# A change to a kernel

A Trainium2 kernel in raw Bass. Each change is traced through the code before it is run; then its result is given, and at the end why.

## The inputs

From the reference program:

~~~python
D_MODEL = 1024
BATCH = 1
SEQ = 256
DEPTH = 2
N_EVEN = (DEPTH + 1) // 2
N_ODD = DEPTH // 2
RMS_EPS = 1e-6
A_HEADS = 8
A_KV_HEADS = 2
A_HEAD_DIM = 64
A_WINDOW = 128
B_HEADS = 4
B_KEY_DIM = 64
B_VAL_DIM = 128
B_GATE_RANK = 16
B_GATE_TAU = 16.0
B_CHUNK = 64
C_HEADS = 8
C_HEAD_DIM = 128
C_BLOCK = 256
C_TOPK = 3
C_ROW_BLOCK = 128
REL_BUCKETS = 32
REL_MAX_DIST = 128
REL_HEADS = 8
MOE_GROUPS = 4
MOE_EXPERTS_PER_GROUP = 8
MOE_EXPERTS = MOE_GROUPS * MOE_EXPERTS_PER_GROUP
MOE_TOPK = 2
MOE_HIDDEN = 512
MOE_ROW_BLOCK = 128
EVEN_SPLITS = (A_HEADS * A_HEAD_DIM, A_KV_HEADS * A_HEAD_DIM, A_KV_HEADS * A_HEAD_DIM,
               B_HEADS * B_KEY_DIM, B_HEADS * B_KEY_DIM, B_HEADS * B_VAL_DIM,
               B_HEADS * B_VAL_DIM, B_GATE_RANK)
EVEN_IN = sum(EVEN_SPLITS)
EVEN_MIX = A_HEADS * A_HEAD_DIM + B_HEADS * B_VAL_DIM
ODD_MIX = C_HEADS * C_HEAD_DIM
DEPTH_2 = 1
NSA_HEADS = 8
NSA_KV_GROUPS = 2
NSA_HEAD_DIM = 64
CMP_LEN = 32
CMP_STRIDE = 16
def setup_inputs(seed=0):
    out = dict(first_inputs(seed))
    for name, value in second_inputs(seed + 1).items():
        if name != "x":
            out[name + "_2"] = value
    return out
def setup_inputs(seed=0):
    import zlib
    import numpy as np
    out = dict(_drawn_inputs(seed))
    spreads = {}
    factors = {'a_q_norm': 3.801,
     'a_k_norm': 2.677,
     'a_sinks': 3.364,
     'c_q_norm': 8.0,
     'c_k_norm': 5.949,
     'moe_b_group': 4.232,
     'moe_b_expert': 3.59,
     'attn_norm_2': 5.194,
     'cmp_pos_2': 28.352,
     'hg_norm_2': 32.728,
     'ffn_norm_2': 11.629,
     'b_grp_2': 9.439,
     'b_rtr_2': 35.191,
     'final_norm_2': 26.838}
    for name, (base, spread) in spreads.items():
        noise = np.random.default_rng([zlib.crc32(name.encode()), seed]).standard_normal(out[name].shape)
        drawn = base * np.exp(spread * noise) if base else spread * noise
        out[name] = jnp.asarray(drawn.astype(out[name].dtype))
    for name, factor in factors.items():
        out[name] = (out[name] * factor).astype(out[name].dtype)
    return out
~~~

## The kernel

This version passes the check below. Parts that the changes do not touch are left out, as marked.

~~~python
import math
import concourse.bass as bass
from concourse import mybir
F32 = mybir.dt.float32
I32 = mybir.dt.int32
ALU = mybir.AluOpType
ACT = mybir.ActivationFunctionType
AX = mybir.AxisListType
P = 128
TOK = 256
TILES = TOK // P
D = 1024
DC = D // P
E = 32
FF = 512
GROUPS = 4
PER_GROUP = 8
BLOCK = 64
SEATS = BLOCK // TILES
PICKS = 2 * P
# ... lines 21 to 29 left out
LEVELS = (32, 16, 8, 4, 2, 1)
ROPE_DIM = 16
ROPE_THETA = 500000.0
CMP_LEN, CMP_STRIDE = 32, 16
N_CMP = (TOK - CMP_LEN) // CMP_STRIDE + 1
# ... lines 35 to 38 left out
    def sem(self, name):
        self.sems.append(self.nc.alloc_semaphore(name=f"{self.name}_{name}"))
        return self.sems[-1]
# ... lines 42 to 47 left out
class Chain:
    def __init__(self, eng, sem):
        self.eng, self.sem, self.n = eng, sem, 0
    def __call__(self, ins):
        self.n += 1
        ins.then_inc(self.sem, 1)
        self.eng.wait_ge(self.sem, self.n)
# ... lines 55 to 60 stand in the diff
                       (mem["rt"][:, :, GROUPS:], w_rtr.rearrange("(p c) n -> p c n", p=P)),
                       (mem["rb"][:, 0:GROUPS], b_grp.partition_broadcast(P)),
# ... lines 63 to 82 stand in the diff
    def prefetch(self, sp):
        self.load_router(sp)
        for u in range(2):
            self.load_up(sp, u, u, 0)
            self.load_down(sp, u, u, 0)
def expert_stage(nc, stage, experts, x, h, hT, gate1, scale2, shift2, gate2, norm_w, consts, mem, ps, x_banks, turn_banks, following=None, store=None,
                 opens=False):
    sem = stage.sem
    rt, rb = mem["rt"], mem["rb"]
    ident, tri, ones, iota, order = (consts[k] for k in ("ident", "tri", "ones", "iota", "order"))
    small = mem["small"]
    slots, comb, nsteps, starts = mem["slots"], mem["comb"], mem["nsteps"], mem["starts"]
    selw, sorted_x = mem["selw"], mem["sorted_x"]
# ... lines 96 to 105 stand in the diff
    bank_acc, bank_H, bank_T, bank_G, bank_Y = ps[0:4], ps[4], ps[5], ps[6], ps[7]
    rt_landed, w1_landed, w3_landed, w2_landed = experts.rt_landed, experts.w1_landed, experts.w3_landed, experts.w2_landed
    out_made, x_kept, squared, root_asked, root_done, root_ready, rows_ready = (
        sem(n) for n in ("out_made", "x_kept", "squared", "root_asked", "root_done", "root_ready", "rows_ready"))
    x_turned, xT_act, xT_dve, weights_ready, offset_done = (sem(n) for n in ("x_turned", "xT_act", "xT_dve", "weights_ready", "offset"))
    logits_done, picked, placed, counted, steps_ready = sem("logits"), sem("picked"), sem("placed"), sem("counted"), sem("steps")
    exp_done, exp_asked = sem("exp_done"), sem("exp_asked")
    sel_built, selw_built, gathered, sorted_act, sorted_dve = (sem(n) for n in ("sel_built", "selw_built", "gathered", "sorted_act", "sorted_dve"))
    starts_ready, xw_ready, first_dve = sem("starts"), sem("xw"), sem("first_dve")
    sel_turned, selT_copied = sem("sel_turned"), sem("selT_copied")
    w1_used, up_done, silu_done, hm_ready, turned, hT_copied = (
        sem("w1_used"), sem("up"), sem("silu"), sem("hm"), sem("turned"), sem("hT_copied"))
    down_done, dve_step = sem("down"), sem("dve_step")
    y_copied = [sem("y_act"), sem("y_dve")] if gate2 is None else [sem("y_gated")]
    scattered = [sem(f"scattered{b}") for b in range(4)]
    if store is not None:
        end_ready, stored = sem("end_ready"), sem("stored")
    if store is not None or opens:
# ... lines 124 to 129 left out
    RANK, FIRST, COUNT = (bank_T[:, i * TILES * E:(i + 1) * TILES * E] for i in range(3))
    PLACE, OFFSET = bank_Y[:, 0:TILES * E], bank_T[:, 0:NR]
    HALF = FF // 2
# ... lines 133 to 139 stand in the diff
    PAIRS = E // 2
    def steps(eng):
        return eng.value_load(nsteps[0:1, 0:1], min_val=1, max_val=ROUNDS)
    def wait_sorted(eng, n):
        eng.wait_ge((sorted_act, sorted_dve)[n % 2], n // 2 + 1)
    def sync(sp, loads=None):
        sp.wait_ge(out_made, 4)
# ... lines 147 to 166 stand in the diff
                refill(0, off)
            with sp.Fori(1, E // 6) as k:
                for off in range(6):
                    refill(k, off)
# ... lines 171 to 180 stand in the diff
        if following is not None:
            for n, freed in zip(range(following.AHEAD), (w1_used, up_done, down_done)):
                sp.wait_ge(freed, rounds * E)
                following.load(sp, n)
        if store is not None:
            sp.wait_ge(xw_ready, rounds * E + 1)
            loads(sp)
            for t in range(TILES):
                for c in range(2):
                    cols = slice(c * 512, (c + 1) * 512)
# ... lines 191 to 195 left out
        for half in range(2):
# ... lines 197 to 199 left out
    def tensor(pe):
# ... lines 201 to 211 left out
        for b in range(4):
            nc.tensor.matmul(bank_acc[b][:, :], ident[:, :], x[:, b // 2, (b % 2) * 512:(b % 2) * 512 + 512], start=True, stop=True)
# ... lines 214 to 217 left out
        m.then_inc(placed, 1)
# ... lines 219 to 222 left out
        for n, (t, c) in enumerate(GATHERS):
            if c == 0:
                pe.wait_ge(rows_ready, t + 1)
                pe.wait_ge(sel_built, t + 1)
# ... lines 227 to 247 stand in the diff
                m = nc.tensor.transpose(HT[:, c, :], hm[:, c::2], ident[:, :])
            m.then_inc(turned, 1)
        def down(e, slot, nth, fresh=False):
            pe.wait_ge(hT_copied, e + 1)
            if not fresh:
                for c in y_copied:
                    pe.wait_ge(c, e)
            pe.wait_ge(w2_landed[slot], nth * 16)
            for k in range(4):
                for half in range(2):
                    m = nc.tensor.matmul(bank_Y[64 * half:64 * half + 64, :],
                                         hTs[:, k % 2, (k // 2) * 64:(k // 2) * 64 + 64],
                                         experts.slots[slot][2][:, k, half * 512:half * 512 + 512],
                                         start=(k == 0), stop=(k == 3), skip_group_check=True)
# ... lines 262 to 277 stand in the diff
        rounds = steps(pe)
        with pe.Fori(0, rounds) as r:
# ... lines 280 to 333 stand in the diff
        return place(xw[:, 0, c, t * SEATS:(t + 1) * SEATS], XG[n % len(XG)][:, 0:SEATS], c)
    def all_columns(n, place):
        t, c = GATHERS[n]
        return place(sorted_x[:, c, t, 0:PICKS], XG[n % len(XG)], c)
    def first_window(eng_copy, t, chunks):
        return eng_copy(xw[:, 0, 0:chunks, t * SEATS:(t + 1) * SEATS], sorted_x[:, 0:chunks, t, 0:SEATS])
    def scalar(act):
# ... lines 341 to 344 left out
        def root(t):
            act.wait_ge(root_asked, t + 1)
            nc.scalar.activation(rs[:, t:t + 1], total[:, t:t + 1], ACT.Sqrt, scale=1.0 / D).then_inc(root_done, 1)
# ... lines 348 to 350 left out
        def scale_rows(t):
            act.wait_ge(root_ready, t + 1)
            nc.scalar.activation(h[:, t, :].rearrange("q (c p) -> q c p", c=DC), x[:, t, :].rearrange("q (p c) -> q c p", c=DC), ACT.Copy,
                                 scale=rs[:, t:t + 1]).then_inc(rows_ready, 1)
# ... lines 355 to 372 left out
        for n in range(0, len(GATHERS), 2):
            act.wait_ge(gathered, n + 1)
# ... lines 375 to 381 left out
        act.wait_ge(sorted_act, len(GATHERS) // 2)
        act.wait_ge(sorted_dve, len(GATHERS) // 2)
        act.wait_ge(starts_ready, 1)
        act.wait_ge(steps_ready, 1)
        rounds = steps(act)
# ... lines 387 to 391 left out
        with act.Fori(0, rounds) as r:
            def hidden(e, u, first=False):
                act.wait_ge(up_done, e + 1)
                if not first:
                    act.wait_ge(hm_ready, e)
                nc.scalar.activation(sil, H1[u], ACT.Silu).then_inc(silu_done, 1)
            def result(e, u):
                if gate2 is None:
                    act.wait_ge(down_done, e + 1)
                    copy_y(nc.scalar.copy, u, 0).then_inc(y_copied[0], 1)
# ... lines 402 to 407 left out
            with act.Fori(1, PAIRS - 1) as i:
# ... lines 409 to 415 left out
            hidden(r * E + (E - 1), 1)
            window(0, r * E + E)
# ... lines 418 to 424 stand in the diff
            act.wait_ge(end_asked, t + 1)
            nc.scalar.activation(rs[:, t:t + 1], total[:, t:t + 1], ACT.Sqrt, scale=1.0 / D).then_inc(end_root, 1)
        if opens:
# ... lines 428 to 435 left out
            nc.scalar.activation(h[:, 1, 512:], bank_acc[3], ACT.Copy, scale=rs[:, 1:2])
        elif store is None:
            for b in (1, 3):
                finished(b, rounds, act, nc.scalar.copy)
        else:
# ... lines 441 to 447 stand in the diff
                nc.scalar.activation(rs[:, t:t + 1], total[:, t:t + 1], ACT.Sqrt, scale=1.0 / D).then_inc(end_root, 1)
    def prepare(dve, link):
        dve.wait_ge(norm_w.landed, 16 * norm_w.marked)
        if scale2 is not None:
# ... lines 452 to 454 left out
        nc.vector.memset(floor, D * EPS)
        link(nc.vector.tensor_tensor(turned_rows, turned_rows, eye, ALU.mult))
        link(nc.vector.tensor_reduce(wT, turned_rows, AX.X, ALU.add))
        if shift2 is not None:
# ... lines 459 to 468 left out
    def vector(dve):
        link = Chain(dve, dve_step)
# ... lines 471 to 495 left out
        ask(1)
        keep_turned(1)
# ... lines 498 to 504 stand in the diff
            dve.wait_ge(offset_done, 1)
            link(nc.vector.tensor_tensor(rb, OFFSET, rb, ALU.add))
# ... lines 507 to 527 left out
        orders = order[:, 0:E].unsqueeze(1).to_broadcast([P, TILES, E])
# ... lines 529 to 541 left out
        link(nc.vector.tensor_tensor(oh2, keyed, bc(key2, E), ALU.is_equal))
        dve.sem_inc(picked, 1)
        nc.vector.tensor_tensor(gdiff, gl, bc(gmax, GROUPS), ALU.subtract)
# ... lines 545 to 555 stand in the diff
        seats = small[:, 3:5, :]
        dve.wait_ge(placed, 1)
        link(nc.vector.tensor_tensor(seats, picks, PLACE.unsqueeze(1).to_broadcast([P, 2, TILES * E]), ALU.mult))
        link(nc.vector.tensor_reduce(places, seats.rearrange("p k (t n) -> p (k t) n", t=TILES), AX.X, ALU.add))
        for t in range(TILES):
            link(nc.vector.tensor_scalar(sel[t], iota[:, 0:PICKS], places[:, t:t + 1], None, ALU.is_equal))
            nc.vector.scalar_tensor_tensor(sel[t], iota[:, 0:PICKS], places[:, TILES + t:TILES + t + 1], sel[t],
                                           ALU.is_equal, ALU.add).then_inc(sel_built, 1)
        def normed(out, rows, c):
            if shift2 is None:
                return nc.vector.tensor_scalar(out, rows, wT[:, c:c + 1], None, ALU.mult)
            return nc.vector.tensor_scalar(out, rows, wT[:, c:c + 1], shT[:, c:c + 1], ALU.mult, ALU.add)
        def keep_sorted(n):
            dve.wait_ge(gathered, n + 1)
# ... lines 570 to 592 left out
        base = by_tile(small[:, 3, :])
        link(nc.vector.tensor_tensor(keyed, oh1, oh2, ALU.add))
        link(nc.vector.scalar_tensor_tensor(base, by_tile(RANK), 1000.0, keyed, ALU.add, ALU.mult))
        for k in range(ROUNDS):
            m = nc.vector.tensor_scalar(slots[:, :, k * E:(k + 1) * E], base, 1000.0 + SEATS * k, None, ALU.subtract)
# ... lines 598 to 605 left out
        nc.vector.tensor_tensor(oh1, oh1, bc(w_b, E), ALU.mult)
        link(nc.vector.tensor_tensor(oh2, oh2, bc(w_a, E), ALU.mult))
        for k in range(ROUNDS):
# ... lines 609 to 614 stand in the diff
                q = r * PAIRS + i
                for u in range(2):
                    e = r * E + i * 2 + u
                    dve.wait_ge(silu_done, e + 1)
# ... lines 619 to 625 stand in the diff
                    dve.wait_ge(down_done, e + 1)
# ... lines 627 to 634 stand in the diff
                link(nc.vector.scalar_tensor_tensor(total[:, t:t + 1], halves[:, t, 0:1], halves[:, t, 1:2], floor, ALU.add, ALU.add))
                dve.sem_inc(end_asked, 1)
            def invert_end(t):
# ... lines 638 to 641 left out
            nc.vector.tensor_copy(x[:, 0, 0:512], bank_acc[0])
            ask_end(0)
            link(nc.vector.tensor_copy(x[:, 0, 512:], bank_acc[1]))
# ... lines 645 to 666 left out
        for landed in w1_landed:
# ... lines 668 to 678 left out
def host_constants():
# ... lines 680 to 686 left out
    c["iota"] = np.tile(np.arange(PICKS, dtype=f), (P, 1))
# ... lines 688 to 701 left out
    half = ROPE_DIM // 2
# ... lines 703 to 719 left out
        self.t, self.words, self.at = nc.alloc_sbuf_tensor("arena", [P, words], F32), words, 0
# ... lines 721 to 737 left out
MB = 512
class Modulation:
# ... lines 740 to 745 left out
    def slots(arena, n):
        return arena.take([n, DC, MB]), arena.take([n, MB], parts=1)
    def load(self, sp, slots, u, col, landed):
        cols = bass.ds(col, MB)
        sp.dma_start(slots[0][:, u], self.wv[:, :, cols]).then_inc(landed, 16)
        sp.dma_start(slots[1][:, u], self.b[:, cols]).then_inc(landed, 16)
    def accumulate(self, eng, slots, u, out, step, done):
        nc, wt = self.nc, slots[0][:, u]
        for k in range(DC):
            if k == 0:
                m = nc.vector.tensor_scalar(out, wt[:, 0, :], self.ccol[:, 0:1], None, ALU.mult)
            else:
                eng.wait_ge(step, done + k)
                m = nc.vector.scalar_tensor_tensor(out, wt[:, k, :], self.ccol[:, k:k + 1], out, ALU.mult, ALU.add)
            m.then_inc(step, 1)
        eng.wait_ge(step, done + DC)
        nc.vector.tensor_tensor(out[0:1, :], out[0:1, :], slots[1][:, u], ALU.add).then_inc(step, 1)
    def finisher(self, stage, blocks, banks, consts, to=None):
# ... lines 764 to 782 left out
class NormWeight:
    def __init__(self, stage, tile, sums):
        self.tile, self.landed, self.n, self.marked = tile, stage.sem("norm_w"), 0, 0
# ... lines 786 to 789 left out
    def fetch(self, sp, w_row, mark=False):
# ... lines 791 to 794 left out
    def wait(self, eng):
        eng.wait_ge(self.landed, 16 * self.n)
def start_stage(nc, c_vec, ccol, m, x, h, hT, x_dram, early, hot_dram, rel_bias, norm_sums, first_norm, blocks, first_items, arena, misc, banks,
                consts, quads):
    stage = Stage(nc, "start")
    sem = stage.sem
    mark = arena.at
    ident = consts["ident"]
    ORDER = (2, 0, 3, 1)
    HC, ROWS = DC // 2, 3 * DC
    slots = arena.take([len(ORDER), DC, MB])
    arena.at = misc
    part = arena.take([2, MB])
    hot, rb = arena.take([2, SKEW], parts=REL_BUCKETS + 1), arena.take([HEADS], parts=REL_BUCKETS + 1)
    crep, rows, cols = arena.take([DC, 32]), arena.take([P], parts=ROWS), arena.take([2, 3, DC])
    paired = arena.take([HEADS], parts=REL_BUCKETS + 1)
    assert arena.at <= misc + 5 * D
    arena.at = misc + 5 * D
# ... lines 813 to 817 left out
    landed = [sem(f"w{n}") for n in range(len(ORDER))]
    c_landed, c_ready, c_spread, early_landed, x_landed, rows_landed = (
        sem(n) for n in ("c", "silu", "c_spread", "early", "x", "rows"))
    masked, heads_paired, made, kept_act, kept_dve = (sem(n) for n in ("masked", "heads_paired", "made", "kept_act", "kept_dve"))
    rows_turned, summed, parted, column_made, column_kept = (
        sem(n) for n in ("rows_turned", "summed", "parted", "column_made", "column_kept"))
    squared, root_asked, root_done, scaled, x_turned, step = (sem(n) for n in ("sq", "ask", "root", "scaled", "x_turned", "dve"))
    with nc.Block() as block:
# ... lines 826 to 829 left out
        def _(sp):
            def load_block(n):
                sp.dma_start(slots[:, n], m.wv[:, :, ORDER[n] * MB:ORDER[n] * MB + MB]).then_inc(landed[n], 16)
# ... lines 833 to 835 left out
            sp.dma_start(rows[0:2 * DC], m.b[:, 0:2 * D].rearrange("o (r q) -> (o r) q", q=P)).then_inc(rows_landed, 16)
# ... lines 837 to 842 left out
        def _(pe):
# ... lines 844 to 862 left out
            pe.wait_ge(early_landed, 16 * (len(early) + 3))
# ... lines 864 to 886 left out
        def _(dve):
# ... lines 888 to 905 left out
            dve.wait_ge(early_landed, 16 * (len(early) + 3))
# ... lines 907 to 928 left out
        def _(act):
# ... lines 930 to 937 left out
            def partial(n):
# ... lines 939 to 941 left out
                nc.scalar.copy(part[:, n % 2], banks[n % 2]).then_inc(parted, 1)
# ... lines 943 to 961 left out
    arena.at = mark
    return stage, table
class SkewedBias:
# ... lines 965 to 967 left out
        self.kept, self.landed = [stage.sem(f"skew_kept{i}") for i in range(2)], [stage.sem(f"bias_landed{i}") for i in range(2)]
    def store(self, eng, table, i):
        eng.dma_start(self.scratch[i], table[:, i].unsqueeze(1).to_broadcast([HEADS, self.COPIES, SKEW])).then_inc(self.kept[i], 16)
    def wait_kept(self, eng, i):
        eng.wait_ge(self.kept[i], 16)
# ... lines 973 to 977 left out
    def wait(self, eng, i):
        eng.wait_ge(self.landed[i], 16 * P // self.COPIES)
def norm_stage(nc, tag, x, out, norm_w, scale, shift, outT=None, ident=None, banks=None, store=None,
               loads=None, ready_too=None, chunked=False):
    stage = Stage(nc, tag)
    sem = stage.sem
    w, ss, rs = norm_w.tile, norm_w.sums[:, 0], norm_w.sums[:, 1]
    squared, root_asked, root_done, step, ready, turned = (sem(n) for n in ("sq", "ask", "root", "dve", "ready", "turned"))
    kept = sem("kept")
    HC = DC // 2
    def part(ap, half):
# ... lines 989 to 991 left out
    def placed(ap, half):
# ... lines 993 to 1052 left out
def turn_stage(nc, tag, jobs, ident, banks):
    stage = Stage(nc, tag)
    sem = stage.sem
    pairs = [(src, w, i, min(2, n - i), dst) for src, w, n, dst in jobs for i in range(0, n, 2)]
    turned, copied = sem("turned"), [sem("copied_dve"), sem("copied_act")]
    with nc.Block() as block:
        @block.tensor
        def _(pe):
            for j, (src, w, i, m, dst) in enumerate(pairs):
                if j >= 8:
                    pe.wait_ge(copied[j % 2], (j - 8) // 2 + 1)
                for k in range(m):
                    for t in range(TILES):
                        last = nc.tensor.transpose(banks[j % 8][0:w, k * TOK + t * P:k * TOK + (t + 1) * P],
                                                   src[:, t, (i + k) * w:(i + k + 1) * w], ident[:, :])
                last.then_inc(turned, 1)
# ... lines 1069 to 1082 left out
class Columns:
    def __init__(self, nc, tag, w, kc, width, arena, at=None, slots=2):
        self.stage, self.w, self.kc, self.width, self.slots = Stage(nc, tag), w, kc, width, slots
        self.N = w.shape[1] // width
        self.wt = arena.take([slots, kc, width]) if at is None else arena.view([slots, kc, width], at, P)
        self.landed = [self.stage.sem(f"w{u}") for u in range(slots)]
    def load(self, sp, b, u):
        src = self.w[:, bass.ds(b * self.width, self.width)]
# ... lines 1091 to 1094 left out
def project_stage(nc, columns, inT, out, arena, banks, gate=None, add=False, ahead=None, tmp=None, side=None, first=None):
    stage = columns.stage
    sem = stage.sem
    mark = arena.at
    wt, width, kc, N = columns.wt, columns.width, columns.kc, columns.N
    landed, row_done, copied, step = columns.landed, sem("row"), [sem("copied0"), sem("copied1")], sem("dve")
# ... lines 1101 to 1113 left out
    with nc.Block() as block:
# ... lines 1115 to 1154 left out
        def _(dve):
# ... lines 1156 to 1164 left out
            else:
                dve.sem_inc(copied[1], 2)
                def body(b, i, u):
                    dve.wait_ge(row_done, i * 2 + (u + 1))
                    for t in range(TILES):
# ... lines 1170 to 1174 left out
                        else:
                            nc.vector.tensor_tensor(tmp[:, t], src, at(gate, t, b), ALU.mult).then_inc(step, 1)
# ... lines 1177 to 1180 left out
    arena.at = mark
def project_beside_stage(nc, columns, inT, out, arena, banks, modulation, blocks):
    stage = columns.stage
    sem = stage.sem
    mark = arena.at
    wt, width, kc, N, SLOTS = columns.wt, columns.width, columns.kc, columns.N, columns.slots
    landed, row_done, copied = columns.landed, sem("row"), [sem("copied0"), sem("copied1")]
# ... lines 1188 to 1235 left out
    arena.at = mark
def head_norm_stage(nc, tag, jobs, arena, finish=None, loads=None, gated=None):
    stage = Stage(nc, tag)
    sem = stage.sem
# ... lines 1240 to 1245 left out
    landed, root_asked, root_done, step = sem("w"), sem("ask"), sem("root"), sem("dve")
# ... lines 1247 to 1296 left out
    arena.at = mark
def attend_stage(nc, tag, jobs, ident, arena, psum, side=None, bias_wait=None):
    stage = Stage(nc, tag)
    sem = stage.sem
# ... lines 1301 to 1308 left out
    scores, scaled, maxed, probs, turned, pt_copied, outs, written, step, astep = (sem(n) for n in names)
# ... lines 1310 to 1427 left out
    arena.at = mark
GLA_HEADS, GLA_K, GLA_V, GLA_RANK = 4, 64, 128, 16
HG_HEADS, HG_K, HG_V = 4, 128, 128
def decay_stage(nc, tag, abT, up, brow, landed, g, consts, arena, banks):
    stage = Stage(nc, tag)
    sem = stage.sem
# ... lines 1434 to 1436 left out
    made, absolute, logged, step, astep = (sem(n) for n in ("z", "abs", "log", "dve", "act"))
# ... lines 1438 to 1463 left out
    arena.at = mark
def gla_stage(nc, tag, g, qT, kT, k, v, out, consts, arena, psum, banks):
    stage = Stage(nc, tag)
    sem = stage.sem
# ... lines 1468 to 1474 left out
    sums, exps, decayed, attn, masked, upd, states, outs, step = (
        sem(n) for n in ("sums", "exps", "decayed", "attn", "masked", "upd", "states", "outs", "dve"))
    Bs, Rs = banks[0][:, :].rearrange("p (f n) -> p f n", f=FC), banks[1][:, :].rearrange("p (t n) -> p t n", t=TILES)
    def U(c, rows, f):
        at = (c // 2) * FC * GLA_V + f * GLA_V
# ... lines 1480 to 1487 left out
                m = nc.tensor.matmul(Rs[:, t, :], consts["after"][:, :], g[:, t, :], start=True, stop=True)
# ... lines 1489 to 1554 left out
    arena.at = mark
# ... lines 1556 to 1560 left out
        self.landed, self.sig, self.asked, self.exped, self.made, self.step = (
            stage.sem(n) for n in ("lb", "sig", "lb_asked", "lb_exp", "f_made", "f_dve"))
# ... lines 1563 to 1576 left out
        link = Chain(dve, self.step)
# ... lines 1578 to 1591 left out
def hgrn_stage(nc, tag, g, qT, kT, k, v, out, consts, arena, banks):
    stage = Stage(nc, tag)
    sem = stage.sem
# ... lines 1595 to 1601 left out
    sums, exps, decayed, upd, asked, exped, split, level, added, states, outs, step = (
        sem(n) for n in ("sums", "exps", "decayed", "upd", "asked", "exped", "split", "level", "added", "states", "outs", "dve"))
    collected = sem("collected")
    flat = lambda ap: ap.rearrange("p h n -> p (h n)")
    with nc.Block() as block:
# ... lines 1607 to 1613 left out
                m = nc.tensor.matmul(banks[2 + t][:, :], consts["after"][:, :], g[:, t, :], start=True, stop=True)
# ... lines 1615 to 1659 left out
        def _(dve):
# ... lines 1661 to 1705 left out
            last = len(LEVELS)
# ... lines 1707 to 1722 left out
    arena.at = mark
def rope_stage(nc, tag, jobs, arena):
    stage = Stage(nc, tag)
    step = stage.sem("dve")
    mark = arena.at
    half = ROPE_DIM // 2
# ... lines 1729 to 1745 left out
    arena.at = mark
def compress_stage(nc, tag, inT, pos, w_k, w_v, kcT, vc, consts, arena, banks, beside):
    stage = Stage(nc, tag)
    sem = stage.sem
# ... lines 1750 to 1755 left out
    landed, turned, added, made, roped, back, step = (sem(n) for n in ("w", "turned", "added", "made", "roped", "back", "dve"))
# ... lines 1757 to 1770 left out
            nc.tensor.transpose(banks[0][0:hd, 0:CMP_LEN], prow, consts["ident"][0:CMP_LEN, 0:CMP_LEN]).then_inc(turned, 1)
# ... lines 1772 to 1779 left out
                m = nc.tensor.transpose(banks[2][0:hd, g * 64:g * 64 + N_CMP], kc[:, g, :], consts["ident"][0:N_CMP, 0:N_CMP])
# ... lines 1781 to 1807 left out
    arena.at = mark
# ... lines 1809 to 1813 left out
        self.stage, self.loads, self.inputs, self.AHEAD = Stage(nc, tag), loads, inputs, ahead
        self.wt = [arena.view([DC * 512], at, P) for at in places]
        self.landed = [self.stage.sem(f"w{u}") for u in range(self.SLOTS)]
# ... lines 1817 to 1819 left out
        src = self.loads[n]
        kc, width = src.shape[0] // P, src.shape[1]
        rows = "(p c) n -> p c n" if n < self.inputs else "(c p) n -> p c n"
        sp.dma_start(self.tile(n, kc, width), src.rearrange(rows, p=P)).then_inc(self.landed[n % self.SLOTS], 16)
# ... lines 1824 to 1828 left out
        self.landed, self.n = stage.sem("open_cols"), 0
# ... lines 1830 to 1841 left out
        self.stage, self.slots, self.sources = Stage(nc, tag), slots, sources
        self.landed = [self.stage.sem(f"block{u}") for u in range(len(slots))]
        self.slot, self.nth = {}, {}
# ... lines 1845 to 1854 left out
def second_mixer_stage(nc, ring, done, x, h, hT, w, opening, norm_w, consts, arena, psum, banks, plan, final_norm, store):
    stage = ring.stage
    sem = stage.sem
    mark = arena.at
    ident, upto, after = consts["ident"], consts["upto"], consts["after"]
    half = ROPE_DIM // 2
# ... lines 1861 to 1883 left out
    PAIRS = CMP_LEN // 2
# ... lines 1885 to 1888 left out
    arena.at = here
# ... lines 1890 to 1908 left out
        sem(n) for n in ("pos_turned", "c_turned", "added", "c_made", "c_roped", "kc_turned"))
    kd_ready, ks_turned, kw_turned, ks_copied, kw_copied, kc_copied = (
        sem(n) for n in ("kd_ready", "ks_turned", "kw_turned", "ks_copied", "kw_copied", "kc_copied"))
# ... lines 1912 to 1916 left out
        sem(n) for n in ("scores", "scaled", "maxed", "probs", "normed", "turned", "pt_copied", "outs", "o_kept"))
    upd, asked, level_exp, split, level, added_up, ready, hg_outs = (
        sem(n) for n in ("upd", "asked", "level_exp", "split", "level", "collected", "ready", "hg_outs"))
    squared, root_asked, root_done, hg_normed, hg_turned, hg_copied = (
        sem(n) for n in ("squared", "root_asked", "root_done", "hg_normed", "hg_turned", "hg_copied"))
    sig_merge, wz_ready, silu_done = sem("sig_merge"), sem("wz"), sem("silu")
    brn_made, brn_kept, brh_made, mix_ready, mix_turned, mix_copied, step = (
        sem(n) for n in ("brn_made", "brn_kept", "brh_made", "mix_ready", "mix_turned", "mix_copied", "dve"))
    x_turned, open_act, open_dve, open_squared, open_asked, open_rooted, open_ready = (
        sem(n) for n in ("x_turned", "open_act", "open_dve", "open_sq", "open_ask", "open_root", "open_ready"))
    UNITS = [(t, s, branch) for t in range(TILES) for s in range(2) for branch in range(3)]
    S = psum[:, 1024:2048].rearrange("p (i n) -> p i n", i=4)
# ... lines 1929 to 1934 left out
    with nc.Block() as block:
# ... lines 1936 to 1964 left out
        def _(pe):
# ... lines 1966 to 2118 left out
            for t in range(TILES):
                for hd in range(HG_HEADS):
                    for c in (2 * t, 2 * t + 1):
                        part = slice(64 * (c % 2), 64 * (c % 2) + 64)
                        nc.tensor.matmul(banks[6 + t][part, hd * HG_V:(hd + 1) * HG_V], A[part, hd * TILES + t, :],
                                         hi[part, t, hd * HG_V:(hd + 1) * HG_V], start=(hd == 0), stop=(c == 0), skip_group_check=True)
                for hd in range(HG_HEADS):
                    for c in (2 * t, 2 * t + 1):
                        if c:
                            part = slice(64 * (c % 2), 64 * (c % 2) + 64)
# ... lines 2129 to 2489 left out
    arena.at = mark
# ... lines 2491 to 2500 left out
    stage = blocks.stage
    sem = stage.sem
    mark = arena.at
    ident, upto, after = consts["ident"], consts["upto"], consts["after"]
    N = 2320
    W, FC = GLA_HEADS * GLA_K, 2
    experts = plan[2]
# ... lines 2508 to 2511 left out
    sinks, wq, wk, wo, up, brow, quads = (w[n] for n in ("sinks", "q_norm", "k_norm", "out_norm", "up", "bias", "quads"))
# ... lines 2513 to 2516 left out
    arena.at = FIRST_ROWS
# ... lines 2518 to 2523 left out
    part, btile = arena.take([2, MB]), arena.take([2, 2, MB])
# ... lines 2525 to 2540 left out
        sem(n) for n in ("k_squared", "q_squared", "root_asked", "root_done", "q_ready", "kd_ready"))
    qb_turned, qb_copied, q_turned, q_copied, kd_turned, kd_copied, ab_turned, ab_copied = (
        sem(n) for n in ("qb_turned", "qb_copied", "q_turned", "q_copied", "kd_turned", "kd_copied", "ab_turned", "ab_copied"))
# ... lines 2544 to 3616 left out
def kernel(**inputs):
# ... lines 3618 to 3627 left out
    for name, a in host_constants().items():
        arrays[f"const_{name}_dram"] = a
        consts[name] = nc.dram_tensor(f"const_{name}_dram", a.shape, _mybir.dt.from_np(a.dtype), kind="ExternalInput").ap()
# ... lines 3631 to 3634 left out
~~~

## The check

Each version is built for the chip and then run in the instruction-level simulator with its race detector on. The run must end, and the outputs must be finite and agree with the reference within bounds. A version can fail by a data race, a semaphore race, a deadlock, NaN or inf, wrong values, a read of memory that it has not written, or a refusal by the build. The simulator fills memory that was never written with NaN and refuses most reads of bytes that still belong to an earlier tile.

## Change 1, to the kernel above

~~~diff
--- before.py
+++ after.py
@@ -55,6 +55,8 @@
 class Experts:
     SLOTS = 3
     LOADS = tuple(len(range(slot, E, 3)) for slot in range(3))
+    SPARE = 3
+    LOADS_W1 = tuple(1 + len(range(4 + slot, E, 3)) for slot in range(3))
     def __init__(self, stage, mem, extra, w_grp, b_grp, w_rtr, b_rtr, w1, w3, w2):
         self.mem = mem
         self.router = ((mem["rt"][:, :, 0:GROUPS], w_grp.rearrange("(p c) n -> p c n", p=P)),
@@ -63,20 +65,32 @@
                        (mem["rb"][:, GROUPS:], b_rtr.partition_broadcast(P)))
         self.slots = [(mem["w1b"][:, u], mem["w3b"][:, u], mem["w2b"][:, u]) for u in range(2)] + [extra]
         self.rt_landed = stage.sem("router_landed")
+        self.spare_landed = stage.sem("spare_landed")
         self.w1_landed, self.w3_landed, self.w2_landed = ([stage.sem(f"{w}_landed{u}") for u in range(3)]
                                                           for w in ("w1", "w3", "w2"))
         ups = lambda w: w.rearrange("(j two) (p c) n -> two j p c n", two=2, p=P)
         self.w1, self.w3 = ups(w1), ups(w3)
-        self.w2 = w2.rearrange("(j two) (half p c) n -> two j p half c n", two=2, half=2, p=P)
+        self.w1_of, self.w3_of = (w.rearrange("e (p c) n -> e p c n", p=P) for w in (w1, w3))
+        self.w2_of = w2.rearrange("e (p k) n -> e p k n", p=P)
+        self.w2 = w2.rearrange("(j two) (p k) n -> two j p k n", two=2, p=P)
     def load_w1(self, sp, slot, u, pair):
         sp.dma_start(self.slots[slot][0], self.w1[u, pair]).then_inc(self.w1_landed[slot], 16)
     def load_w3(self, sp, slot, u, pair):
         sp.dma_start(self.slots[slot][1], self.w3[u, pair]).then_inc(self.w3_landed[slot], 16)
+    def load_spare(self, sp, half, place):
+        src = self.w1[self.SPARE % 2, self.SPARE // 2][:, half * 4:half * 4 + 4]
+        sp.dma_start(place.rearrange("p t n -> p (t n)").rearrange("p (c n) -> p c n", c=4), src).then_inc(self.spare_landed, 16)
+    def load_w1_of(self, sp, slot, e):
+        sp.dma_start(self.slots[slot][0], self.w1_of[e]).then_inc(self.w1_landed[slot], 16)
+    def load_w3_of(self, sp, slot, e):
+        sp.dma_start(self.slots[slot][1], self.w3_of[e]).then_inc(self.w3_landed[slot], 16)
+    def load_down_of(self, sp, slot, e):
+        sp.dma_start(self.slots[slot][2], self.w2_of[e]).then_inc(self.w2_landed[slot], 16)
     def load_up(self, sp, slot, u, pair):
         self.load_w1(sp, slot, u, pair)
         self.load_w3(sp, slot, u, pair)
     def load_down(self, sp, slot, u, pair):
-        sp.dma_start(self.slots[slot][2].rearrange("p (half c) n -> p half c n", half=2), self.w2[u, pair]).then_inc(self.w2_landed[slot], 16)
+        sp.dma_start(self.slots[slot][2], self.w2[u, pair]).then_inc(self.w2_landed[slot], 16)
     def load_router(self, sp):
         for dst, src in self.router:
             sp.dma_start(dst, src).then_inc(self.rt_landed, 16)
@@ -96,10 +110,10 @@
     flat_hT = hT.rearrange("p c n -> p (c n)")
     xT = flat_hT.rearrange("p (t c n) -> p t c n", t=TILES, c=DC)
     sel = [flat_hT[:, t * D:t * D + PICKS] for t in range(TILES)]
-    y = flat_hT[:, 0:D].rearrange("p (two n) -> p two n", two=2)
+    y = flat_hT[:, 0:D].rearrange("p (u n) -> p u n", u=2)
     hm, sil, hTs, selT = (flat_hT[:, D + 256 * i:D + 256 * (i + 1)] for i in range(4))
     hTs = hTs.rearrange("p (c n) -> p c n", c=2)
-    selT = selT.rearrange("p (t n) -> p t n", t=TILES)
+    selT = selT.rearrange("p (u n) -> p u n", u=2)
     xw, row = mem["xw"], norm_w.tile
     cols, halves, total, rs, floor = norm_w.cols, norm_w.halves, norm_w.total, norm_w.root, norm_w.floor
     wT, shT = cols[:, 0], cols[:, 1]
@@ -133,7 +147,7 @@
     H1 = [bank[:, 0:HALF] for bank in (bank_H, bank_G)]
     H3 = [bank[:, HALF:FF] for bank in (bank_H, bank_G)]
     HT = bank_T[:, 0:256].rearrange("p (c n) -> p c n", c=2)
-    ST = bank_T[:, 256:512].rearrange("p (t n) -> p t n", t=2)
+    ST = bank_T[:, 256:512].rearrange("p (u n) -> p u n", u=2)
     XG = [bank[:, 0:PICKS] for bank in (bank_G, bank_H, bank_Y)]
     DIRECT = DC - 2
     GATHERS = [(t, c) for t in range(TILES) for c in range(DC)]
@@ -147,20 +161,27 @@
         experts.load_up(sp, 2, 0, 1)
         sp.wait_ge(x_kept, 4)
         experts.load_down(sp, 2, 0, 1)
+        sp.wait_ge(rows_ready, TILES)
+        sp.wait_ge(placed, 1)
+        experts.load_spare(sp, 0, x)
         sp.wait_ge(steps_ready, 1)
+        sp.wait_ge(gathered, len(GATHERS))
+        experts.load_spare(sp, 1, h)
         rounds = steps(sp)
         with sp.Fori(0, rounds) as r:
+            def refill_w1(k, off):
+                early = isinstance(k, int) and k == 0 and off <= experts.SPARE + 3
+                sp.wait_ge(w1_used, r * E + k * 6 + (off - 3 if early else off - 2))
+                experts.load_w1_of(sp, (off - 1) % 3, k * 6 + off)
+            def refill_w3(k, off):
+                sp.wait_ge(up_done, r * E + k * 6 + (off - 2))
+                experts.load_w3_of(sp, off % 3, k * 6 + off)
             def refill_down(k, off):
                 sp.wait_ge(down_done, r * E + k * 6 + (off - 2))
-                experts.load_down(sp, off % 3, off % 2, k * 3 + off // 2)
-            def refill_up(k, off):
-                slot, u, pair, done = off % 3, off % 2, k * 3 + off // 2, r * E + k * 6 + (off - 2)
-                sp.wait_ge(w1_used, done)
-                experts.load_w1(sp, slot, u, pair)
-                sp.wait_ge(up_done, done)
-                experts.load_w3(sp, slot, u, pair)
+                experts.load_down_of(sp, off % 3, k * 6 + off)
             def refill(k, off):
-                refill_up(k, off)
+                refill_w1(k, off + 1)
+                refill_w3(k, off)
                 if not (isinstance(k, int) and k * 6 + off == 3):
                     refill_down(k, off - 1)
             for off in range(3, 6):
@@ -171,10 +192,12 @@
             last = E // 6
             refill(last, 0)
             refill_down(last, 0)
-            refill_up(last, 1)
+            refill_w3(last, 1)
             refill_down(last, 1)
             with sp.If(rounds > r + 1):
                 sp.wait_ge(down_done, r * E + E)
+                experts.load_spare(sp, 0, x)
+                experts.load_spare(sp, 1, h)
                 for slot, u, pair in ((0, 0, 0), (1, 1, 0), (2, 0, 1)):
                     experts.load_up(sp, slot, u, pair)
                     experts.load_down(sp, slot, u, pair)
@@ -227,21 +250,26 @@
             if n >= len(XG):
                 wait_sorted(pe, n - len(XG))
             nc.tensor.matmul(XG[n % len(XG)], h[:, t, c * P:(c + 1) * P], sel[t], start=True, stop=True).then_inc(gathered, 1)
-        def up(w, out, landed, used, u, slot, nth):
-            pe.wait_ge(landed[slot], nth * 16)
+        spare = [part.rearrange("p t n -> p (t n)")[:, c * FF:(c + 1) * FF] for part in (x, h) for c in range(4)]
+        def up(w, out, landed, used, u, nth):
+            pe.wait_ge(landed, nth * 16)
             for c in range(DC):
                 for half in range(2):
-                    m = nc.tensor.matmul(out[64 * half:64 * half + 64, :], xw[:, u, c, :],
-                                         w[:, c, half * HALF:(half + 1) * HALF],
+                    m = nc.tensor.matmul(out[64 * half:64 * half + 64, :].rearrange("p (q c) -> p q c", c=2), xw[:, u, c, :],
+                                         w[c].rearrange("p (q half c) -> p half q c", half=2, c=2)[:, half],
                                          start=(c == 0), stop=(c == DC - 1), skip_group_check=True)
             m.then_inc(used, 1)
-        def up_first(e, u, slot, nth, fresh=False):
+        def up_first(e, u, place, fresh=False):
+            slot, nth = place
             pe.wait_ge(xw_ready, e + 1)
             if not fresh:
                 pe.wait_ge(hm_ready, e - 1)
-            up(experts.slots[slot][0], H1[u], w1_landed, w1_used, u, slot, nth)
+            if slot is None:
+                up(spare, H1[u], experts.spare_landed, w1_used, u, nth)
+            else:
+                up([experts.slots[slot][0][:, c] for c in range(DC)], H1[u], w1_landed[slot], w1_used, u, nth)
         def up_second(u, slot, nth):
-            up(experts.slots[slot][1], H3[u], w3_landed, up_done, u, slot, nth)
+            up([experts.slots[slot][1][:, c] for c in range(DC)], H3[u], w3_landed[slot], up_done, u, nth)
         def turn(e):
             pe.wait_ge(hm_ready, e + 1)
             for c in range(2):
@@ -262,16 +290,17 @@
             m.then_inc(down_done, 1)
         def turn_sel(q):
             pe.wait_ge(selw_built, q + 1)
-            for t in range(TILES):
-                m = nc.tensor.transpose(ST[:, t, :], selw[:, t, :], ident[:, :])
+            for u in range(2):
+                m = nc.tensor.transpose(ST[:, u, :], selw[:, u, :], ident[:, :])
             m.then_inc(sel_turned, 1)
-        def scatter(q):
+        def scatter(e, u, q):
             for c in y_copied:
-                pe.wait_ge(c, q * 2 + 2)
+                pe.wait_ge(c, e + 1)
             pe.wait_ge(selT_copied, q + 1)
-            for t in range(TILES):
-                for half in range(2):
-                    nc.tensor.matmul(bank_acc[2 * t + half][:, :], selT[:, t, :], y[:, half, :], start=False, stop=False,
+            for half in range(2):
+                for t in range(TILES):
+                    rows = slice(64 * half + SEATS * t, 64 * half + SEATS * (t + 1))
+                    nc.tensor.matmul(bank_acc[2 * t + half][:, :], selT[rows, u, :], y[rows, u, :], start=False, stop=False,
                                      skip_group_check=True).then_inc(scattered[2 * t + half], 1)
         pe.wait_ge(first_dve, 1)
         pe.wait_ge(steps_ready, 1)
@@ -280,54 +309,61 @@
             base = r * E
             def turn_of(k, off):
                 return off % 3, r * experts.LOADS[off % 3] + k * 2 + (off // 3 + 1)
+            def first_of(k, off):
+                if isinstance(k, int) and k * 6 + off == experts.SPARE:
+                    return None, r * 2 + 2
+                slot = off if isinstance(k, int) and k * 6 + off < experts.SPARE else (off - 1) % 3
+                nth = 1 if isinstance(k, int) and k * 6 + off < experts.SPARE else k * 2 + ((off + 2) // 3)
+                return slot, r * experts.LOADS_W1[slot] + nth
             def step(k, off):
-                e = base + (k * 6 + off)
+                e, first = base + (k * 6 + off), isinstance(k, int) and k == 0
                 slot, nth = turn_of(k, off)
                 before = turn_of(k, off - 1) if off else turn_of(k - 1, 5)
-                u, second = off % 2, isinstance(k, int) and k * 6 + off == 1
-                up_first(e, u, slot, nth, second)
+                u, second = off % 2, first and off == 1
                 q = r * PAIRS + (k * 3 + off // 2)
-                if u == 0:
-                    turn_sel(q - 1)
-                elif not second:
-                    pe.wait_ge(selT_copied, q)
+                up_first(e, u, first_of(k, off), second)
                 turn(e - 1)
                 up_second(u, slot, nth)
-                if u == 1 and not second:
-                    scatter(q - 1)
+                if not second:
+                    scatter(e - 2, u, q - 1)
+                if u == 1:
+                    turn_sel(q)
                 down(e - 1, *before, second)
-            up_first(base, 0, *turn_of(0, 0), True)
+            up_first(base, 0, first_of(0, 0), True)
             up_second(0, *turn_of(0, 0))
             for off in range(1, 6):
                 step(0, off)
             with pe.Fori(1, E // 6) as k:
                 for off in range(6):
                     step(k, off)
-            last, q = E // 6, r * PAIRS + (PAIRS - 1)
-            step(last, 0)
-            pe.wait_ge(selT_copied, q)
-            scatter(q - 1)
-            turn(base + (E - 2))
-            down(base + (E - 2), *turn_of(last, 0))
-            up_first(base + (E - 1), 1, *turn_of(last, 1))
+            last, q, end = E // 6, r * PAIRS + (PAIRS - 1), base + (E - 1)
+            up_first(end - 1, 0, first_of(last, 0))
+            turn(end - 2)
+            up_second(0, *turn_of(last, 0))
+            down(end - 2, *turn_of(last - 1, 5))
+            turn(end - 1)
+            scatter(end - 3, 0, q - 1)
+            scatter(end - 2, 1, q - 1)
+            turn_sel(q)
+            down(end - 1, *turn_of(last, 0))
+            up_first(end, 1, first_of(last, 1))
             up_second(1, *turn_of(last, 1))
-            turn_sel(q)
-            turn(base + (E - 1))
-            down(base + (E - 1), *turn_of(last, 1))
-            scatter(q)
+            scatter(end - 1, 0, q)
+            turn(end)
+            down(end, *turn_of(last, 1))
+            scatter(end, 1, q)
         if opens:
             pe.wait_ge(end_rows, 2)
             for half, bank in enumerate((bank_H, bank_T)):
                 for c in range(4):
                     nc.tensor.transpose(bank[:, c * P:(c + 1) * P], h[:, 0, 4 * half + c::DC], ident[:, :])
     def copy_y(eng_copy, u, half):
-        return eng_copy(y[BLOCK * u:BLOCK * (u + 1), half, :], bank_Y[64 * half:64 * half + 64, :])
-    def gate_y(u, half):
         rows = slice(64 * half, 64 * half + 64)
-        return nc.vector.tensor_tensor(y[BLOCK * u:BLOCK * (u + 1), half, :], bank_Y[rows, :],
-                                       gate2[rows, half * 512:half * 512 + 512], ALU.mult)
+        return eng_copy(y[rows, u, :], bank_Y[rows, :])
+    def gate_y(u):
+        return nc.vector.tensor_tensor(y[:, u, :], bank_Y, gate2[:, 0:512], ALU.mult)
     def finished(b, rounds, eng, eng_copy):
-        eng.wait_ge(scattered[b], rounds * PAIRS)
+        eng.wait_ge(scattered[b], rounds * E)
         eng_copy(x[:, b // 2, (b % 2) * 512:(b % 2) * 512 + 512], bank_acc[b][:, :])
     def first_columns(n, place):
         t, c = GATHERS[n]
@@ -418,7 +454,7 @@
             result(r * E + (E - 2), 0)
             result(r * E + (E - 1), 1)
         def square_end(b):
-            act.wait_ge(scattered[b], rounds * PAIRS)
+            act.wait_ge(scattered[b], rounds * E)
             nc.scalar.activation(h[:, b // 2, (b % 2) * 512:(b % 2 + 1) * 512], bank_acc[b], ACT.Square,
                                  accum_out=halves[:, b // 2, b % 2:b % 2 + 1]).then_inc(end_squared, 1)
         def root_end(t):
@@ -441,7 +477,7 @@
             nc.scalar.preload_act_table(ACT.Sqrt)
             for t in range(TILES):
                 for c in range(2):
-                    act.wait_ge(scattered[2 * t + c], rounds * PAIRS)
+                    act.wait_ge(scattered[2 * t + c], rounds * E)
                     nc.scalar.activation(h[:, t, c * 512:(c + 1) * 512], bank_acc[2 * t + c], ACT.Square,
                                          accum_out=halves[:, t, c:c + 1]).then_inc(end_squared, 1)
                 act.wait_ge(end_asked, t + 1)
@@ -498,7 +534,6 @@
         invert(1)
         nc.vector.memset(slots[:, :, ROUNDS * E:], -1000.0)
         nc.vector.memset(comb[:, :, ROUNDS * E:], 0.0)
-        nc.vector.memset(selw, 0.0)
         nc.vector.memset(starts, 0)
         link(nc.vector.memset(sorted_x[:, :, :, PICKS:], 0.0))
         if shift2 is not None:
@@ -545,11 +580,11 @@
         link(nc.vector.tensor_tensor(scalars[:, 40:42], m2, m1, ALU.subtract))
         dve.sem_inc(exp_asked, 1)
         def build(q):
-            for t in range(TILES):
-                for u in range(2):
+            for u in range(2):
+                for t in range(TILES):
                     g = q * 2 + u
-                    at = BLOCK * u + SEATS * t
-                    m = nc.vector.tensor_scalar(selw[:, t, at:at + SEATS], iota[:, 0:SEATS],
+                    at = selw[:, u].rearrange("p (half t s) -> p half t s", half=2, t=TILES)[:, :, t]
+                    m = nc.vector.tensor_scalar(at, iota[:, 0:SEATS].unsqueeze(1).to_broadcast([P, 2, SEATS]),
                                                 slots[:, t, bass.ds(g, 1)], comb[:, t, bass.ds(g, 1)],
                                                 ALU.is_equal, ALU.mult)
             return m
@@ -609,6 +644,8 @@
             m = nc.vector.tensor_tensor(comb[:, :, k * E:(k + 1) * E], oh1, oh2, ALU.add)
         link(m)
         build(0).then_inc(selw_built, 1)
+        if gate2 is not None:
+            link(nc.vector.tensor_copy(gate2[64:128, 0:512], gate2[64:128, 512:1024]))
         rounds = steps(dve)
         with dve.Fori(0, rounds) as r:
             with dve.Fori(0, PAIRS) as i:
@@ -619,7 +656,7 @@
                     nc.vector.tensor_tensor(hm, sil, H3[u], ALU.mult).then_inc(hm_ready, 1)
                     dve.wait_ge(turned, e + 1)
                     nc.vector.tensor_copy(hTs, HT).then_inc(hT_copied, 1)
-                    if u == 1:
+                    if u == 0:
                         dve.wait_ge(sel_turned, q + 1)
                         nc.vector.tensor_copy(selT, ST).then_inc(selT_copied, 1)
                         build(q + 1).then_inc(selw_built, 1)
@@ -627,8 +664,7 @@
                     if gate2 is None:
                         copy_y(nc.vector.tensor_copy, u, 1).then_inc(y_copied[1], 1)
                     else:
-                        gate_y(u, 0)
-                        gate_y(u, 1).then_inc(y_copied[0], 1)
+                        gate_y(u).then_inc(y_copied[0], 1)
         if opens:
             def ask_end(t):
                 dve.wait_ge(end_squared, 2 * t + 2)
~~~

### Trace

1. Hunks in order.
- `Experts`: `SPARE`, `LOADS_W1`, `spare_landed`; per-expert views `w1_of`, `w3_of`, `w2_of`; w2 rows become `(p k)`.
- Views `y`, `selT`, `ST` are indexed by u.
- `sync`: spare w1 for expert 3 goes into x and h; w1 is refilled one expert ahead.
- `tensor`: `up` takes interleaved columns; `first_of`; `turn_sel` and `scatter` are rewritten and moved.
- `copy_y`, `gate_y`, and `scattered` thresholds of `rounds * E`.
- `vector`: the `selw` memset goes; `build` is rewritten; half of gate2 is copied; `selT` is copied at u == 0.

2. w1 slots. Do loads and waits agree? Experts 0, 1, 2 use slots 0, 1, 2, and expert 3 the spare. `first_of(0,4)` gives slot 0, nth 2; e=6 (k=1, off=0) gives slot 2, nth 2; e=7 slot 0, nth 3; e=30 slot 2, nth 10; e=31 slot 0, nth 11. `LOADS_W1` is 1+10, 1+9, 1+9 = (11, 10, 10). The counts match, also for `r * LOADS_W1[slot]`.

3. w1 refills. e=4 waits `w1_used` 1, e=5 waits 2, e=6 waits 3 (`early`, off=6 included). e=7 waits 5, the count after expert 4 left slot 0. The loop covers 7 to 30 and `refill(last, 0)` loads 31. w3 of e waits `up_done` e-2, and w2 the same on `down_done`; experts 3 to 31 are each loaded once. No slot is overwritten while still being read.

4. Spare memory. x holds 2·1024 words = 4 chunks of 512, and h the same. Who still reads x? ACT's row scaling is covered by `rows_ready` at 2. PE's identity matmuls precede the `placed` increment, and MATMULs complete in order. h is last read by the gathers, covered by `gathered` at 16. PE waits `spare_landed` for (r·2+2)·16, the full sum of both DMAs. The next round reloads after `down_done` reaches r·E+E. Final writes of x or h follow `scattered[b]` at rounds·E. All ordered.

5. Column permutation. `up` puts hidden 4q+2·half+c at partition 64·half+seat, column 2q+c. `hm[:, c::2]` turned gives row p hidden 4p+2·half+c. `down` uses k with c = k%2, half = k//2, hence hidden 4p+k, and w2 is `(p k)`. The values agree.

6. Scatter. `build` fills selw[:, u] at 64·half+32·t+s for both halves, so all 256 columns are written without the memset. y is written on rows 64·half, with seat t·32+s. `scatter` uses rows 64·half+32·t, starts 0, 32, 64, 96, a legal K=32 row tile. Each goes to its own bank 2t+half, so no bank receives two row tiles. The identity matmuls set the bits that start=False relies on. Each bank gets one increment per expert: rounds·E.

7. Gate. `gate_y` needs columns 512:1024 of gate2 at 0:512 on partitions 64 to 127; the linked copy does that before the loop. It has one PSUM input and one SBUF input, which is legal.

8. y reuse. y[:, u] for e is written after `down_done` e+1. scatter(e-2) stands before down(e-1) on PE, so its read is over. `selT` of pair q is copied after `turn_sel(q)`, which follows both scatters of q-1. Ordered.

9. Deadlock? At even e0 DVE waits `sel_turned` q+1. PE reaches `turn_sel(q)` in step e0+1 after scatter(e0-1), which wants `y_copied` e0, already given by DVE. down(e0) wants `hT_copied`, given before that wait. In the tail, scatter(end-2) wants `y_copied` end-1, supplied after down(end-2), which PE issued earlier. No cycle on the printed lines.

10. bank_T holds HT in columns 0:256 and ST in 256:512, on all 128 partitions. The old even step ran `turn_sel(q - 1)` before `turn(e - 1)`, when down(e-2) had already waited `hT_copied`. The new odd step runs turn(e-1), up_second(e), scatter(e-2), turn_sel(q), down(e-1). What orders turn_sel's write against DVE's `tensor_copy(hTs, HT)` for e-1?
- e=1: turn(0) raises `turned` to 1 and DVE may read HT. PE goes on through up_second(1), skips scatter, and waits only `selw_built` 1, raised before the loop. `hT_copied` 1 is awaited only later, in down(0).
- e=3: scatter(1) waits `y_copied` 2 and `selT_copied` 1. Both precede DVE's HT copy for expert 2. `selw_built` 2 came from `build(1)` in pair 0.
- Tail: turn(end-1), the scatters (`y_copied` at most end-1), turn_sel(q), then down(end-1) with the wait.
So nothing orders DVE's read of HT against PE's write of ST.

11. Are disjoint columns enough? The Trainium skill's PSUM page says TensorE writing and VectorE reading one bank and quadrant at once is a collision even at disjoint columns. It asks for semaphores by bank × quadrant. In the steps up_second's 16 matmuls lie between and normally give DVE time, but that is timing, not an edge. The kernel elsewhere keeps whole banks apart: Silu reads H1 only after `up_done`, although `w1_used` would cover H1's bytes.

12. The reverse pair: could turn(e) hit the ST read? It waits `hm_ready` e+1, and DVE's hm(e) follows its selT copy in the FIFO. That direction is closed; only the one in step 10 is open.

13. Weighing. Slot counts, permutation, scatter rows and spare memory all hold. The lines after `for landed in w1_landed:` are left out and carry no weight. The remaining fault is the unordered PE write and DVE read in bank_T, first met at expert 1. A bank-level ordering check would report it; a check by bytes or by actual overlap may let it through. The forecast is a data race, with real doubt.

Verdict before the run: it fails with a data race (chance of passing: 45 in 100).

### Result

The version failed with a data race.

~~~text
PsumBankConflict: PSUM bank conflict (core 0): PE WRITE(psum) and the earlier DVE READ(psum) both use PSUM bank 5, partitions 0-31, and nothing orders them: the earlier instruction is DVE instruction #208 and engine PE is only synchronized with DVE instructions through #207.
Prior Instruction I-3102 : DVE TensorCopy wait:S[l0_moe_turned]>=R[DVE_tmp_3097] out=[dt.float32@hT_set+1536:[[2048, 128], [1, 256]]] in=[dt.float32@psum_set+2560:[[4096, 128], [1, 256]]]  update:S[l0_moe_hT_copied]++1
Current Instruction I-1231 :  PE Matmult wait:S[l0_moe_selw_built]>=R[PE_tmp_1228] out=[dt.float32@psum_set+2816:[[4096, 128], [1, 128]]] in=[dt.float32@const_ident_set:[[128, 128], [1, 128]], dt.float32@arena_set+4624:[[44928, 128], [1, 128]]] start_tensor_calc=True stop_tensor_calc=True is_transpose=True tile_size=(128, 128) tile_position=(0, 0) 
~~~

## Trying a fix

Step 10 found this. I-3102 is its `tensor_copy(hTs, HT)` (DVE #208), and I-1231, in bank 5, is a transpose of `turn_sel`; PE knows DVE only through #207. `turn_sel(q)` must first await `hT_copied` 2q+1, in steps and tail alike.

~~~diff
--- before.py
+++ after.py
@@ -290,4 +290,5 @@
             m.then_inc(down_done, 1)
         def turn_sel(q):
+            pe.wait_ge(hT_copied, q * 2 + 1)
             pe.wait_ge(selw_built, q + 1)
             for u in range(2):
~~~

At both calls the latest `turn` is for expert 2q, whose HT copy raises `hT_copied` to 2q+1. DVE makes that copy before it waits for `sel_turned` q+1, and at both calls PE has passed `hm_ready` 2q+1 in `turn`, so all that the copy still needs is `turned`, which comes from earlier PE work, and no cycle arises. `down` already waits for the same count next. The reverse read is covered by `hm_ready`. The remaining risk is a second fault in left-out lines or in the spare loads. Chance of passing: 80 in 100.

The patched version passed the check.

The run confirms that one wait in `turn_sel` orders both of its call sites and that no further fault shows in the simulator; the patched version was not run on a chip. The patch cures the fault, with only the edge that was missing. It gives up the overlap of the ST transposes with DVE's HT copy; the moved scatters and the spare loads stay.

## Why change 1 failed

The rule that decides is the PSUM page's: two engines are kept apart by bank and quadrant, not by address, so HT and ST count as one place.

Before the change, `turn_sel(q - 1)` stood before `turn(e - 1)`, after the previous `down` had waited for the latest HT copy. A chip is exposed too: the page gives `PSUM_COLLISION` and wrong reads if the accesses overlap. Whether `up_second`'s matmuls always prevent that was not run.

The trace in hindsight. Step 10 decided it, and step 11 supplied the bank rule; both hold. Recounted: `LOADS_W1` is (11, 10, 10), the w1 waits are 1, 2, 3 and then 5 for experts 4 to 7, there are 16 gathers, and `up_second` has 16 matmuls. The first result settles the doubt in step 13: the checker orders by bank and does not let disjoint columns pass. Step 12 holds on the code, and the patched version passed with no wait added for that direction. The remark in step 11 that the matmuls normally give DVE time was not run.

To carry over. When a PE write is moved to between another PE write and the wait for that write's reader, and both outputs share a quadrant of a PSUM bank, check that the reader's completion is awaited before the moved write, even if the columns are disjoint. The same holds for any accesses of two different engines to one bank and quadrant.
